# A change to a kernel

A Trainium2 kernel in Tile. Each change is traced through the code before it is run; then its result is given, and at the end why.

## The inputs

From the reference program:

~~~python
D_MODEL = 1024
BATCH = 1
SEQ = 128
DEPTH = 1
DEC_BATCH = 1
DEC_SEQ = 1024
PAST_LEN = 128
GRID_W = 64
HEAD_DIM = 64
WIDTH_A = D_MODEL // 2
N_HEADS_A = WIDTH_A // HEAD_DIM
WIN_R = 8
WIN_C = 16
WIDTH_B = D_MODEL // 4
N_GROUPS_B = 4
GROUP_B = WIDTH_B // N_GROUPS_B
WIDTH_C = D_MODEL // 4
POOL_WINDOWS = (2, 4, 8, 16)
GROUP_C = WIDTH_C // len(POOL_WINDOWS)
Q_BLOCK = 128
EPS = 1e-6
NEG_INF = -1e30
BASE_W = 4 * WIDTH_A + 2 * WIDTH_B + 2 * WIDTH_C
IN_WIDTH = BASE_W + 3 * D_MODEL
SPLIT_POINTS = (WIDTH_A, 2 * WIDTH_A, 3 * WIDTH_A, 4 * WIDTH_A,
                4 * WIDTH_A + WIDTH_B, 4 * WIDTH_A + 2 * WIDTH_B,
                4 * WIDTH_A + 2 * WIDTH_B + WIDTH_C, BASE_W,
                BASE_W + D_MODEL, BASE_W + 2 * D_MODEL)
kernel_name = 'hybrid_natten_fnet_pool_diffusion_step'
_drawn_inputs = setup_inputs
def setup_inputs(seed: int = 0) -> dict:
    key = jax.random.key(seed)
    ks = jax.random.split(key, 20)
    def nrm(k, shape, s):
        return jax.random.normal(k, shape, jnp.float32) * s
    return {
        'x_prompt': nrm(ks[0], (BATCH, SEQ, D_MODEL), 1.0),
        'x_sample': nrm(ks[1], (DEC_BATCH, DEC_SEQ, D_MODEL), 1.0),
        'cache_k': nrm(ks[2], (DEC_BATCH, DEPTH, N_HEADS_A, PAST_LEN, HEAD_DIM), 1.0),
        'cache_v': nrm(ks[3], (DEC_BATCH, DEPTH, N_HEADS_A, PAST_LEN, HEAD_DIM), 1.0),
        'c': nrm(ks[4], (DEC_BATCH, D_MODEL), 1.0),
        'c_ctx': nrm(ks[5], (D_MODEL,), 1.0),
        'norm_g': 1.0 + nrm(ks[6], (DEPTH, D_MODEL), 0.02),
        'w_ada': nrm(ks[7], (DEPTH, D_MODEL, 3 * D_MODEL), 0.5 * D_MODEL ** -0.5),
        'b_ada': nrm(ks[8], (DEPTH, 3 * D_MODEL), 0.01),
        'w_in': nrm(ks[9], (DEPTH, D_MODEL, IN_WIDTH), D_MODEL ** -0.5),
        'q_norm_g': 1.0 + nrm(ks[10], (DEPTH, HEAD_DIM), 0.02),
        'k_norm_g': 1.0 + nrm(ks[11], (DEPTH, HEAD_DIM), 0.02),
        'rpb': nrm(ks[12], (DEPTH, N_HEADS_A, 2 * WIN_R - 1, 2 * WIN_C - 1), 0.1),
        'w_fnet': nrm(ks[13], (DEPTH, WIDTH_B, WIDTH_B), WIDTH_B ** -0.5),
        'w_pool': nrm(ks[14], (DEPTH, len(POOL_WINDOWS), GROUP_C, GROUP_C), GROUP_C ** -0.5),
        'pool_scale': 1.0 + nrm(ks[15], (DEPTH, WIDTH_C), 0.02),
        'p_a': nrm(ks[16], (DEPTH, WIDTH_A, D_MODEL), WIDTH_A ** -0.5),
        'p_b': nrm(ks[17], (DEPTH, WIDTH_B, D_MODEL), WIDTH_B ** -0.5),
        'p_c': nrm(ks[18], (DEPTH, WIDTH_C, D_MODEL), WIDTH_C ** -0.5),
        'w_o': nrm(ks[19], (DEPTH, D_MODEL, D_MODEL), D_MODEL ** -0.5),
    }
def setup_inputs(seed=0):
    import zlib
    import numpy as np
    out = dict(_drawn_inputs(seed))
    spreads = {}
    factors = {'cache_k': 8.0,
     'cache_v': 7.521,
     'norm_g': 2.832,
     'b_ada': 4.419,
     'q_norm_g': 8.0,
     'k_norm_g': 2.739,
     'rpb': 8.0,
     'pool_scale': 8.0}
    for name, (base, spread) in spreads.items():
        noise = np.random.default_rng([zlib.crc32(name.encode()), seed]).standard_normal(out[name].shape)
        drawn = base * np.exp(spread * noise) if base else spread * noise
        out[name] = __import__('jax').numpy.asarray(drawn.astype(out[name].dtype))
    for name, factor in factors.items():
        out[name] = (out[name] * factor).astype(out[name].dtype)
    return out
~~~

## The kernel

This version passes the check below. Parts that the changes do not touch are left out, as marked.

~~~python
from contextlib import ExitStack
import ml_dtypes
import numpy as np
import concourse.bass as bass
import concourse.tile as tile
from concourse import mybir
from concourse.masks import make_identity
from concourse._compat import with_exitstack
F32 = mybir.dt.float32
F32R = mybir.dt.float32r
F16 = mybir.dt.float16
BF16 = mybir.dt.bfloat16
# ... lines 13 to 16 left out
P = 128
D = 1024
KT = 8
NS = 1024
NT = 1152
CH = 384
EPS = 1e-6
KC0 = (0, 8, 24, 32)
CTYPE = (0, 1, 1, 2)
CROT = (0, 1, 2, 0)
GC0 = (16, 8, 0)
UW = 1184
# ... lines 29 to 35 stand in the diff
                y_prompt, y_sample, new_k, new_v):
    nc = tc.nc
    V, S, G, T = nc.vector, nc.scalar, nc.gpsimd, nc.tensor
    pers = ctx.enter_context(tc.tile_pool(name="pers", bufs=1))
    wctx = ctx.enter_context(ExitStack())
    wp = wctx.enter_context(tc.tile_pool(name="wp", bufs=1))
    pctx = ctx.enter_context(ExitStack())
    dr = ctx.enter_context(tc.tile_pool(name="dr", bufs=1, space=bass.MemoryType.DRAM))
    BANKS = {}
    psum = {}
    def banks(name, **counts):
        pctx.close()
        psum["pool"] = pctx.enter_context(tc.tile_pool(name=name, bufs=1, space=bass.MemoryType.PSUM, reuse_waits="tile"))
        BANKS.clear()
        BANKS.update(counts)
    banks("psa", p1=3, s=1, pt=2, po=2)
    def bank(tag, name, shape=(P, 512), dt=F32):
        return psum["pool"].tile(list(shape), dt, tag=tag, name=name, bufs=BANKS[tag])
    def split_r(raw, name):
        n = raw.shape[-1]
        hi = olp.tile([P, 512], F32R, tag="oh", name=f"oh_{name}", bufs=4)
        lo = olp.tile([P, 512], F32R, tag="ol", name=f"ol_{name}", bufs=4)
        V.tensor_copy(hi[:, :n], raw)
        V.tensor_tensor(lo[:, :n], raw, hi[:, :n].bitcast(F32), op=ALU.subtract)
        return hi, lo
    def squares(pool, raws, name):
        ss = pool.tile([P, len(raws)], F32, tag="wss", name=f"wss_{name}", bufs=3)
        for i, r in enumerate(raws):
            square(pool, ss, r, i, name)
        return ss
    def square(pool, ss, r, i, name):
        n = r.shape[-1]
        jk = pool.tile([P, 1024], BF16, tag="wjk", name=f"wjk_{name}{i}", bufs=1)
        S.activation(jk[:, :n], r, AF.Square, scale=1.0 / 16384, accum_out=ss[:, i:i + 1])
    def pow2(x):
        V.tensor_scalar(x.bitcast(I32), x.bitcast(I32), 0x7F800000, None, op0=ALU.bitwise_and)
    def scale_root(pool, pk, name):
        sc_ = pool.tile([P, 3], F32, tag="wsc", name=f"wsc_{name}", bufs=6)
        V.reduce_sum(sc_[:, 2:3], pk, axis=AX.X)
        G.tensor_scalar(sc_[:, 2:3], sc_[:, 2:3], 1e-36, None, op0=ALU.max)
        G.tensor_tensor(sc_[:, 0:1], sc_[:, 2:3], mhalf[:, 0:1], op=ALU.pow)
        return sc_
    def scale_of(pool, ss, pk, name):
        T.matmul(pk, onesp, ss, start=True, stop=True)
        sc_ = scale_root(pool, pk, name)
        pow2(sc_[:, 0:1])
        return sc_
    def inverse_of(sc_):
        V.tensor_tensor(sc_[:, 1:2], sc_[:, 0:1], shs, op=ALU.mult)
        V.reciprocal(sc_[:, 1:2], sc_[:, 1:2])
# ... lines 86 to 92 stand in the diff
            n = src.shape[-1]
# ... lines 94 to 99 stand in the diff
            square(wp, ss, r, i, name)
            yield unit
        pk = bank("po", f"pw_{name}")[:, :len(raws)]
        T.matmul(pk, onesp, ss, start=True, stop=True)
        yield unit
        sc_ = unit["sc"] = scale_root(wp, pk, name)
        unit["inv"] = sc_[:, 1:2]
        yield unit
        pow2(sc_[:, 0:1])
        if "ready" in h_scale:
            inverse_of(sc_)
        yield unit
        for i, raw in enumerate(raws):
            n = raw.shape[-1]
            hi = wp.tile([P, WU], F16, tag="wh", name=f"wh_{name}{i}", bufs=8)
            lo = wp.tile([P, WU], F16, tag="wl", name=f"wl_{name}{i}", bufs=8)
            split16(hi[:, :n], lo[:, :n], raw, sc_)
            unit["w"].append((hi, lo))
            yield unit
    def prep_pair(p):
        return prep([w1[p, i] for i in range(4)], f"q{p}")
    def prep_m(m, name):
        return prep([w3[m][:, 0:512], w3[m][:, 512:1024]], name)
    def run(g, n=99):
        r = None
        for _ in range(n):
            x = next(g, None)
            if x is None:
                break
            r = x
        return r
    def mm3(out, lh, ll, rh, rl, first, last):
        T.matmul(out, lh, rh, start=first, stop=False)
        T.matmul(out, lh, rl, start=False, stop=False)
        T.matmul(out, ll, rh, start=False, stop=last)
    ident = pers.tile([P, P], F32, name="ident")
    make_identity(nc, ident)
    id16 = pers.tile([P, P], F16, name="id16")
    V.tensor_copy(id16, ident)
    ones8 = pers.tile([8, P], F32, name="ones8")
    G.memset(ones8, 1.0)
    onesp = pers.tile([P, P], F32, name="onesp")
    G.memset(onesp, 1.0)
    shs = pers.tile([P, 1], F32, name="shs")
    svb = pers.tile([P, 1], F32, name="svb")
    vrec = pers.tile([P, 4], F32, name="vrec")
# ... lines 146 to 151 stand in the diff
    gs = pers.tile([P, KT, 2], F32, name="gs")
    sh = pers.tile([P, KT, 2], F32, name="sh")
    qgb = pers.tile([P, 64], F32, name="qgb")
    kgb = pers.tile([P, 64], F32, name="kgb")
    qs_ = pers.tile([P, 8], F32, name="qs_")
    ks_ = pers.tile([P, 8], F32, name="ks_")
    kb_ = pers.tile([P, 8], F32, name="kb_")
    with tc.tile_pool(name="hp", bufs=1, side="right") as hp:
        hh, hl = [], []
        for i in range(2):
            hh.append(hp.tile([P, 4, NT], F16, name=f"hh{i}"))
            hl.append(hp.tile([P, 4, NT], F16, name=f"hl{i}"))
        def hk(z, k, a):
            return z[k // 4][:, k % 4, a]
        def m_step(pt, wu, c, k):
            a = slice(c * CH, (c + 1) * CH)
            hi, lo = wu["w"][k // 4]
            b = slice((k % 4) * P, (k % 4) * P + P)
            mm3(pt[:, :CH], hi[:, b], lo[:, b], hk(hh, k, a), hk(hl, k, a), k == 0, k == KT - 1)
        MORDER = (0, 1, 2, 8, 9, 4, 5, 3, 10, 11, 6, 7)
        munits = {}
        def m_ahead(i, c):
            if c == -1 and i + 2 < len(MORDER):
                munits[i + 2] = prep_m(MORDER[i + 2], f"m{i + 2}")
                run(munits[i + 2], 1)
            if i + 1 < len(MORDER) and c < 2:
                r = run(munits[i + 1], {-1: 2, 0: 3, 1: 9}[c])
                if c == 1:
                    munits[i + 1] = r
        def m_chunk(pt, wus, c):
            for k in range(KT):
                m_step(pt, wus, c, k)
        with tc.tile_pool(name="qkv", bufs=1) as qkv:
            def p1_mm(pt, t, wu, k, first, last):
                a = slice(t * P, (t + 1) * P)
                hi, lo = wu["w"][k // 2]
                b = slice((k % 2) * CH, (k % 2) * CH + CH)
                mm3(pt[:, :CH], hk(hh, k, a), hk(hl, k, a), hi[:, b], lo[:, b], first, last)
            def new_pair(p, wu):
                inv = wu["inv"]
                g = qkv.tile([P, 4, 64], F32, tag="grow", name=f"grow{p}", bufs=2)
                gs4 = qkv.tile([P, 4], F32, tag="gs4", name=f"gs4{p}", bufs=2)
                for i, (row, sc_) in enumerate(((qgb, qs_), (kgb, ks_))):
                    V.tensor_scalar(gs4[:, 2 * i:2 * i + 2], sc_[:, 2 * p:2 * p + 2], inv, None, op0=ALU.mult)
                    V.tensor_tensor(g[:, 2 * i:2 * i + 2], row.unsqueeze(1).to_broadcast([P, 2, 64]),
                                    gs4[:, 2 * i:2 * i + 2].unsqueeze(2).to_broadcast([P, 2, 64]), op=ALU.mult)
                f = qkv.tile([P, 4], F32, tag="vf", name=f"vf{p}", bufs=3)
                i8, sv, un, scv = (f[:, i:i + 1] for i in range(4))
                V.tensor_scalar(i8, inv, 0.125, None, op0=ALU.mult)
                V.tensor_tensor(sv, vrec[:, p:p + 1], inv, op=ALU.mult)
                V.tensor_tensor(sv, sv, svb, op=ALU.min)
                pow2(sv)
                V.reciprocal(un, sv)
                V.tensor_tensor(un, un, inv, op=ALU.mult)
                V.reciprocal(scv, un)
                v16 = qkv.tile([P, 9, 2, 2, 64], F16, tag="v16", name=f"v16{p}", bufs=2)
                return {"p": p, "g": g, "inv": inv, "i8": i8, "sv": sv, "un": un, "scv": scv, "v": v16, "toks": {},
                        "v16": v16.rearrange("p t h c d -> p t (h c d)")}
            steps = {"n": 0, "todo": {}, "pool": 0}
            def later(d, f, *a):
                steps["todo"].setdefault(steps["n"] + max(1, d), []).append((f, a))
            def tick():
                steps["n"] += 1
                for f, a in steps["todo"].pop(steps["n"], ()):
                    f(*a)
            def p1_done(c, t, pt, wait):
                p = c["p"]
                sq = qkv.tile([P, 256], F32, tag="sq", name=f"sq{p}_{t}", bufs=2)
                ss = qkv.tile([P, 4], F32, tag="ss", name=f"ss{p}_{t}", bufs=3)
                rs = qkv.tile([P, 4], F32, tag="rs", name=f"rs{p}_{t}", bufs=3)
                rg = qkv.tile([P, 4, 64], F32, tag="rg", name=f"rg{p}_{t}", bufs=3)
                tk = qkv.tile([P, 256], F32, tag="tk", name=f"tk{p}_{t}", bufs=3)
                t16 = qkv.tile([P, 4, 2, 64], F16, tag="tok", name=f"tok{p}_{t}", bufs=9)
                pv = pt[:, 256:384].rearrange("p (h d) -> p h d", h=2)
                tkv = tk.rearrange("p (g d) -> p g d", d=64)
                S.activation(sq, pt[:, :256], AF.Square, scale=c["i8"])
                S.activation(c["v"][:, t, :, 0, :], pv, AF.Copy, scale=c["sv"])
                if t == 8:
                    vo = qkv.tile([P, P], F32, tag="vo", name=f"vo{p}", bufs=1)
                    S.activation(vo, pt[:, 256:384], AF.Copy, scale=c["inv"])
                    nc.sync.dma_start(new_v[2 * p:2 * p + 2].rearrange("h t d -> t h d"), vo.rearrange("p (h d) -> p h d", h=2))
                def roots():
# ... lines 234 to 239 stand in the diff
                    V.tensor_tensor(tk, pt[:, :256], rg.rearrange("p g d -> p (g d)"), op=ALU.mult)
                    if t == 8:
                        nk = qkv.tile([P, 2, 64], F32, tag="nk", name=f"nk{p}", bufs=1)
                        G.tensor_tensor(nk, tkv[:, 2:4], kb_[:, 2 * p:2 * p + 2].unsqueeze(2).to_broadcast([P, 2, 64]), op=ALU.mult)
                        nc.sync.dma_start(new_k[2 * p:2 * p + 2].rearrange("h t d -> t h d"), nk)
                def first_part():
                    S.copy(t16[:, :, 0], tkv)
                def second_part():
                    V.tensor_tensor(t16[:, :, 1], tkv, t16[:, :, 0], op=ALU.subtract)
# ... lines 249 to 255 left out
            def p1_tiles(c, tiles, wu, tags, wait):
                p = c["p"]
                for t in tiles:
                    pt = bank(tags.get(t, "p1"), f"p1_{p}_{t}")
                    for k in range(KT):
                        p1_mm(pt, t, wu, k, k == 0, k == KT - 1)
                        tick()
                        if k == KT - 1:
                            p1_done(c, t, pt, wait)
                        yield
            man = ExitStack()
            man.enter_context(tc.manual_schedule())
            with tc.tile_pool(name="st", bufs=1) as st:
                sm = st.tile([44, P], F32, name="sm")
                nc.sync.dma_start(sm, smalls)
                nc.sync.dma_start(qgb, qgrow.to_broadcast([P, 64]))
                nc.sync.dma_start(kgb, kgrow.to_broadcast([P, 64]))
                wa = {}
                xt = {}
                def load_wa(i):
                    w = st.tile([P, 2, 512], F32, tag="wa", name=f"wa{i}", bufs=NWA)
# ... lines 277 to 283 stand in the diff
                T.transpose(pc[:, :44], sm, ident[:44, :44])
                V.tensor_copy(col, pc[:, :44])
                ex = st.tile([P, 16], F32, name="ex")
                S.activation(ex, col[:, 0:16], AF.Exp, scale=-1.0)
                V.tensor_scalar(ex, ex, 1.0, None, op0=ALU.add)
                V.reciprocal(ex, ex)
                V.tensor_tensor(sil[:, :, 0:2].rearrange("p k c -> p c k"), ex.rearrange("p (c k) -> p c k", c=2),
                                col[:, 0:16].rearrange("p (c k) -> p c k", c=2), op=ALU.mult)
                V.reduce_sum(pick, ident.rearrange("p (g c) -> p c g", g=4)[:, 0:2], axis=AX.X)
                xss = {}
                def xnorms(ts):
                    ss = xss[ts] = st.tile([P, 4], F32, tag="xss", name=f"xss{ts[0]}", bufs=2)
                    n = len(ts)
                    for i, t in enumerate(ts):
                        sq = st.tile([P, D], BF16, tag="xsq", name=f"xsq{t}", bufs=1)
                        S.activation(sq, xt[t], AF.Square, scale=1.0 / 32, accum_out=ss[:, i:i + 1])
                    G.tensor_scalar(ss[:, :n], ss[:, :n], EPS, None, op0=ALU.add)
                    G.tensor_tensor(ss[:, :n], ss[:, :n], mhalf[:, :n], op=ALU.pow)
                def xscale(ts):
                    for i, t in enumerate(ts):
# ... lines 304 to 318 stand in the diff
                    if j == 0:
                        pas[b] = bank("p1", f"pa{b}")
                    pa = pas[b]
                    for q in range(2):
                        k = 2 * j + q
                        g = 32 * (k % 4)
                        T.matmul(pa[g:g + 32], sil[:, k], wa[i][:, q], start=(k < 4), stop=(k >= 4), tile_position=(0, g))
                ars = {}
                def ada_row(b):
                    ars[b] = st.tile([P, 512], F32, tag="ar", name=f"ar{b}", bufs=1)
                    S.copy(ars[b], pas[b])
                def ada_end(b):
                    ar = ars[b]
                    pb = bank("po", f"pb{b}")
                    for j in range(4):
                        T.matmul(pb[:, 2 * j:2 * j + 2], ar[:, j * P:(j + 1) * P], pick, start=True, stop=True)
                    pbv = pb[:, :8].rearrange("p (j c) -> p j c", c=2)
                    kk = slice(2 * b, 2 * b + 2)
                    bsh = col[:, 24 + 2 * b:26 + 2 * b].unsqueeze(2).to_broadcast([P, 2, 2])
                    bsc = col[:, 32 + 2 * b:34 + 2 * b].unsqueeze(2).to_broadcast([P, 2, 2])
                    ng = col[:, 16 + 2 * b:18 + 2 * b].unsqueeze(2).to_broadcast([P, 2, 2])
                    V.tensor_tensor(sh[:, kk, :], pbv[:, 0:2], bsh, op=ALU.add)
                    V.tensor_tensor(gs[:, kk, :], pbv[:, 2:4], bsc, op=ALU.add)
                    V.tensor_scalar(gs[:, kk, :], gs[:, kk, :], 1.0, None, op0=ALU.add)
                    V.tensor_tensor(gs[:, kk, :], gs[:, kk, :], ng, op=ALU.mult)
                def scale_h():
                    ab = st.tile([P, 4], F32, name="ab")
                    V.tensor_reduce(ab[:, 0:1], gs.rearrange("p k c -> p (k c)"), axis=AX.X, op=ALU.max, apply_absolute_value=True)
# ... lines 347 to 358 stand in the diff
                    V.tensor_scalar(hm, pb2[:, :2], 1e-18, 1.0 / 8192, op0=ALU.max, op1=ALU.mult)
# ... lines 360 to 379 stand in the diff
                    pv = bank("po", "pvm")
                    T.transpose(pv[:4, :P], vm, ident)
                    vg = st.tile([4, 1], F32, name="vg")
                    V.tensor_reduce(vg, pv[:4, :P], axis=AX.X, op=ALU.max)
                    V.tensor_scalar(vg, vg, 1e-30, 1.0 / 8192, op0=ALU.max, op1=ALU.mult)
                    V.reciprocal(vg, vg)
                    vd = st.tile([4, 4], F32, name="vd")
                    V.tensor_scalar(vd, ident[:4, :4], vg, None, op0=ALU.mult)
                    pvs = bank("po", "pvs")
                    T.matmul(pvs[:, :4], ones8[:4], vd, start=True, stop=True)
                    V.tensor_copy(vrec, pvs[:, :4])
                def head_scales(kall):
                    km = st.tile([64, 8], F32, name="km")
                    V.tensor_reduce(km, kall.rearrange("p a h t -> p (a h) t"), axis=AX.X, op=ALU.max, apply_absolute_value=True)
                    gm = st.tile([8, 2], F32, name="gm")
                    V.tensor_reduce(gm[:, 0:1], kgb[:8, :], axis=AX.X, op=ALU.max, apply_absolute_value=True)
                    pkm = bank("po", "pkm")
                    T.transpose(pkm[:8, :64], km, ident[:64, :64])
                    V.tensor_reduce(gm[:, 1:2], pkm[:8, :64], axis=AX.X, op=ALU.max)
                    V.tensor_scalar(gm[:, 0:1], gm[:, 0:1], 8.0, 8192.0, op0=ALU.mult, op1=ALU.max)
                    V.tensor_tensor(gm[:, 0:1], gm[:, 0:1], gm[:, 1:2], op=ALU.max)
                    V.tensor_scalar(gm[:, 0:1], gm[:, 0:1], 1.0 / 8192, None, op0=ALU.mult)
                    kd = st.tile([8, 8], F32, name="kd")
                    V.tensor_scalar(kd, ident[:8, :8], gm[:, 0:1], None, op0=ALU.mult)
                    pks = bank("po", "pks")
                    T.matmul(pks[:, :8], ones8, kd, start=True, stop=True)
# ... lines 406 to 492 stand in the diff
            with tc.tile_pool(name="at", bufs=1, reuse_waits="tile") as at:
                mk = at.tile([P, 6, 12, 32], BF16, name="mk")
                def load_bias(c, hd):
                    p = c["p"]
                    g = at.tile([P, 1008], F32, tag="gt", name=f"gt{p}_{hd}", bufs=3)
                    src = bass.AP(tensor=rpbp.tensor, offset=(2 * p + hd) * 23 * 63,
                                  ap=[[63, 8], [1, 16], [1, 993]])
                    nc.sync.dma_start(g[:, :993], src)
                    c["gt"][hd] = g
                def pair_loads(c):
# ... lines 503 to 507 left out
                    ka = at.tile([P, 2, 1280], F16, tag="ka", name=f"ka{p}", bufs=2)
                    kb = at.tile([P, 2, 1280], F16, tag="kb", name=f"kb{p}", bufs=2)
                    c.update(kr=kr, vr=vr, ka=ka, kb=kb, q=[], bias={}, yt={}, vw=[], gt={})
                    load_bias(c, 0)
                def cached_k(c, hd):
                    p = c["p"]
                    kh = at.tile([P, P], F16, tag="kh", name=f"kh{p}{hd}", bufs=2)
                    kl = at.tile([P, P], F16, tag="kl", name=f"kl{p}{hd}", bufs=2)
                    f = ks_[:, 2 * p + hd:2 * p + hd + 1]
                    S.activation(kh, c["kr"][:, hd], AF.Copy, scale=f)
                    def rest():
                        V.scalar_tensor_tensor(kl, c["kr"][:, hd], f, kh, op0=ALU.mult, op1=ALU.subtract)
# ... lines 520 to 571 left out
                def windows(c):
                    for w in range(4):
                        t_ = at.tile([P, 4, 256], F16, tag="vw", name=f"vw{c['p']}_{w}", bufs=6)
                        for i in range(4):
                            r0 = (i % 2) * 64 + KC0[w]
                            nc.sync.dma_start(t_[i * 32:(i + 1) * 32], c["v16"][r0:r0 + 32, i // 2:8:2, :])
                        c["vw"].append(t_)
                def bias_tile(c, p, hd, rb, ct):
                    key = (hd, rb, ct)
                    if key not in c["bias"]:
                        b = at.tile([P, 16, 32], F32, tag="bias", name=f"bias{p}_{hd}_{rb}_{ct}", bufs=4)
# ... lines 583 to 586 left out
                        c0 = GC0[ct]
# ... lines 588 to 596 left out
                def stage_a(it):
# ... lines 598 to 611 left out
                    r0 = 0 if rb == 0 else 4
# ... lines 613 to 628 left out
                def stage_c(it):
# ... lines 630 to 633 left out
                    pts = it["pts"] = at.tile([P, 2, 512], F16, tag="pts", name=f"pts{tag}", bufs=2)
                    S.copy(pts[:, 0, :n], pt[:, :n])
                def stage_c2(it):
                    n, pts = it["n"], it["pts"]
                    V.tensor_tensor(pts[:, 1, :n], it["pt"][:, :n], pts[:, 0, :n], op=ALU.subtract)
                def stage_d(it):
# ... lines 640 to 645 left out
                    po = bank("po", f"po{tag}")
# ... lines 647 to 739 left out
                            gen = p1_tiles(c, (8, 5, 6, 7), wu0, {8: "pt", 5: "po", 6: "p1", 7: "p1"}, 8)
# ... lines 741 to 805 left out
        TW = dict(reuse_waits="tile")
# ... lines 807 to 820 left out
        with ExitStack() as bctx:
# ... lines 822 to 825 left out
            def p_raw(n, pool):
                br, m = PSEQ[n]
                c0, w = {"c": (6, 256), "b": (4, 256), "a": (0, 512)}[br]
                if pool is pf:
                    raw = pool.tile([P, 256], F32, name=f"or{n}")
                else:
                    raw = pool.tile([P, 512], F32, tag="or", name=f"or{n}", bufs=4)
# ... lines 833 to 842 left out
                V.scalar_tensor_tensor(dst, pz[:, :CH], wu["inv"], dst, op0=ALU.mult, op1=ALU.mult)
# ... lines 844 to 848 left out
            with ExitStack() as cctx:
# ... lines 850 to 863 left out
                def two(pool, src, shape, name, tag, lo_eng=V):
                    hi = pool.tile(shape, F32R, tag=tag + "h", name=name + "h", bufs=1)
                    lo = pool.tile(shape, F32R, tag=tag + "l", name=name + "l", bufs=1)
# ... lines 867 to 980 left out
                HALVES = dict(oe=(2, 256, dse, 256), ee=(3, 0, dce, 258), oo=(2, 256, dso, 256), eo=(2, 0, dco, 256))
# ... lines 982 to 1001 left out
                def over_channels(name, fh, fl):
                    nl, w0 = HALVES[name][:2]
# ... lines 1004 to 1013 left out
                def over_positions(name, ah, al):
                    nl, w0, const, ncol = HALVES[name]
# ... lines 1016 to 1081 left out
            olp = actx.enter_context(tc.tile_pool(name="olp", bufs=1, **TW))
# ... lines 1083 to 1089 left out
            PK = {"c": (2, 3), "b": (0, 1), "a": (0, 1, 2, 3)}
# ... lines 1091 to 1094 left out
            def p_chunk(n, c, pool):
                br, m = PSEQ[n]
                hi, lo = punits[n]
# ... lines 1098 to 1100 left out
                ks = PK[br]
# ... lines 1102 to 1113 left out
            def combos(k, q):
# ... lines 1115 to 1123 left out
                def first(n_, d):
# ... lines 1125 to 1157 left out
            with tc.tile_pool(name="gp", bufs=1, **TW) as gp:
# ... lines 1159 to 1231 left out
        w2 = w2ctx.enter_context(tc.tile_pool(name="w2", bufs=1, side="right", **TW))
        gw = w2ctx.enter_context(tc.tile_pool(name="gw", bufs=1, side="right", **TW))
# ... lines 1234 to 1236 left out
        def gate_load(n):
            pr, bi = units[n]
            br = "cba"[bi]
            raws = []
            for i in (0, 1):
                raw = w2.tile([P, 1024], F32, tag="rw", name=f"rw_{br}{pr}{i}", bufs=6)
# ... lines 1243 to 1252 left out
        def weights_gen(n):
# ... lines 1254 to 1258 left out
            def split_unit(raw, name):
                hi = gw.tile([P, 512], F16, tag="wgh", name=f"wgh_{name}", bufs=5)
                lo = gw.tile([P, 512], F16, tag="wgl", name=f"wgl_{name}", bufs=5)
# ... lines 1262 to 1283 left out
        with actx:
            with tc.tile_pool(name="pa", bufs=1, **TW) as pa_pool:
# ... lines 1286 to 1310 left out
        gx = ctx.enter_context(tc.tile_pool(name="gx", bufs=1, **TW))
# ... lines 1312 to 1316 left out
        def wo_unit(n, k, pool, bufs):
            hi = pool.tile([P, 512], F32R, tag="woh", name=f"woh{n}{k}", bufs=bufs)
            lo = pool.tile([P, 512], F32R, tag="wol", name=f"wol{n}{k}", bufs=bufs)
            raw = gx.tile([P, 512], F32, tag="wor", name=f"wor{n}{k}", bufs=4)
# ... lines 1321 to 1333 left out
        for n, (pr, bi) in enumerate(units):
            br = "cba"[bi]
            n_ = f"{br}{pr}"
            inv = gunits[n]["sc"][:, 1:2]
# ... lines 1338 to 1356 left out
            for i in range(7):
# ... lines 1358 to 1381 left out
                if i == 0:
                    p1 = cx(f"p1{n_}")
# ... lines 1384 to 1399 left out
    with tc.tile_pool(name="fo", bufs=1, side="right", **TW) as fo:
# ... lines 1401 to 1438 left out
def _constants():
    f8 = np.float64
    mask = np.full((P, 6, 12, 32), 1e30, np.float32)
    for rb in range(2):
        for ct, cb in ((0, 0), (1, 1), (2, 3)):
            for qr in range(8):
                r = rb * 8 + qr
                rs = min(max(r - 4, 0), 8)
# ... lines 1447 to 1481 left out
    return dict(masks=mask.reshape(P, -1).astype(ml_dtypes.bfloat16), dftch=dch.reshape(P, -1).astype(f), dce=dce.astype(f),
                dco=dco.astype(f), dso=dso.astype(f), dse=dse.astype(f), dpr=dpr.astype(f), poolw=pw_.astype(f),
                pooledge=pe.reshape(P, -1).astype(f))
# ... lines 1485 to 1497 left out
    wa = a["w_ada"][0].reshape(KT, P, 3, 4, 256)
# ... lines 1499 to 1521 left out
def kernel(**inputs):
# ... lines 1523 to 1530 left out
    for name in _INS:
        a = _np.ascontiguousarray(laid[name])
        arrays[f"in_{name}_dram"] = a
        args.append(nc.dram_tensor(f"in_{name}_dram", a.shape, _mybir.dt.from_np(a.dtype), kind="ExternalInput").ap())
    for i, (shape, dtype) in enumerate(_OUTS):
        dt = _mybir.dt.from_np(_np.dtype(dtype))
        args.append(nc.dram_tensor(f"out_{i}_dram", shape, dt, kind="ExternalOutput").ap())
# ... lines 1538 to 1542 left out
~~~

## The check

Each version is built for the chip and then run in the instruction-level simulator with its race detector on. The run must end, and the outputs must be finite and agree with the reference within bounds. A version can fail by a data race, a semaphore race, a deadlock, NaN or inf, wrong values, a read of memory that it has not written, or a refusal by the build. The simulator fills memory that was never written with NaN and refuses most reads of bytes that still belong to an earlier tile. Tile gives a tile its slot at its first write; tiles of one tag take their slots in the order in which the code first writes them, while other ready work may be reordered; a deadlock over slots is found when the kernel is built.

## Change 1, to the kernel above

~~~diff
--- before.py
+++ after.py
@@ -29,7 +29,8 @@
 UOFF = (8, 8 + 1024 + 16)
 WU = 768
 NR = 6
-NWA = 6
+NWA = 4
+NE = 5 * P
 @with_exitstack
 def mixer_layer(ctx: ExitStack, tc: tile.TileContext, xs, xp, smalls, qgrow, kgrow, bgate, wss, wgate, w1, w3, pw, wo,
                 kctx, vctx, rpbp, wfnet, wpool, masks, dftch, dce, dco, dso, dse, dpr, poolw, pooledge,
@@ -86,7 +87,7 @@
     def split16(hi, lo, raw, sc_):
         S.activation(hi, raw, AF.Copy, scale=sc_[:, 0:1])
         V.scalar_tensor_tensor(lo, raw, sc_[:, 0:1], hi, op0=ALU.mult, op1=ALU.subtract)
-    def prep(pieces, name):
+    def prep(pieces, name, halves=False):
         unit = {"w": []}
         raws = []
         for i, src in enumerate(pieces):
@@ -94,6 +95,9 @@
             raw = wp.tile([P, WU], F32, tag="wr", name=f"wr_{name}{i}", bufs=NR)
             nc.sync.dma_start(raw[:, :n], src)
             raws.append(raw[:, :n])
+            if halves and i == 1:
+                yield unit
+        unit["raws"] = raws
         yield unit
         ss = wp.tile([P, len(raws)], F32, tag="wss", name=f"wss_{name}", bufs=3)
         for i, r in enumerate(raws):
@@ -146,6 +150,8 @@
     h_scale = {}
     mhalf = pers.tile([P, 4], F32, name="mhalf")
     G.memset(mhalf, -0.5)
+    eighth = pers.tile([P, 1], F32, name="eighth")
+    G.memset(eighth, 0.125)
     col = pers.tile([P, 44], F32, name="col")
     sil = pers.tile([P, KT, 32], F32, name="sil")
     pick = pers.tile([P, 2], F32, name="pick")
@@ -234,6 +240,8 @@
                     V.reduce_sum(ss, sq.rearrange("p (g d) -> p g d", d=64), axis=AX.X)
                     G.tensor_scalar(rs, ss, EPS, None, op0=ALU.add)
                     G.tensor_tensor(rs, rs, mhalf, op=ALU.pow)
+                    if "gi" in c:
+                        G.tensor_scalar(rs, rs, c["gi"], None, op0=ALU.mult)
                     G.tensor_tensor(rg, c["g"], rs.unsqueeze(2).to_broadcast([P, 4, 64]), op=ALU.mult)
                     V.scalar_tensor_tensor(c["v"][:, t, :, 1, :], pv, c["sv"], c["v"][:, t, :, 0, :], op0=ALU.mult, op1=ALU.subtract)
                 def normed():
@@ -277,7 +285,7 @@
                     nc.sync.dma_start(w, wss[i // 4][:, 2 * (i % 4):2 * (i % 4) + 2])
                     wa[i] = w
                 def load_x(t):
-                    xt[t] = st.tile([P, D], F32, tag="xt", name=f"xt{t}", bufs=6)
+                    xt[t] = st.tile([P, D], F32, tag="xt", name=f"xt{t}", bufs=5)
                     nc.sync.dma_start(xt[t], xs[t * P:(t + 1) * P, :] if t < 8 else xp)
                 V.memset(sil, 0.0)
                 pc = bank("po", "pc")
@@ -304,15 +312,20 @@
                         V.tensor_scalar(xt[t], xt[t], xss[ts][:, i:i + 1], None, op0=ALU.mult)
                 early = 5
                 ebank = ["p1", "p1", "p1", "s", "pt"]
-                XG = ((0, 1, 2), (3, 4, 5), (6, 7, 8))
                 xT = st.tile([P, KT, NT], F32, name="xT")
-                def x_group(ts):
-                    n = len(ts) * P
-                    for k in range(KT):
-                        pt = bank(("s", "pt", "s")[k % 3], f"xt{k}_{ts[0]}")
-                        for i, t in enumerate(ts):
-                            T.transpose(pt[:, i * P:(i + 1) * P], xt[t][:, k * P:(k + 1) * P], ident)
-                        (V.tensor_copy if k % 2 == 0 else S.copy)(xT[:, k, ts[0] * P:ts[0] * P + n], pt[:, :n])
+                nx = [0]
+                def x_group(ts, tags):
+                    n = len(ts)
+                    kk = 2 if n == 2 else 1
+                    for k in range(0, KT, kk):
+                        pt = bank(tags[nx[0] % len(tags)], f"xt{k}_{ts[0]}")
+                        for j in range(kk):
+                            for i, t in enumerate(ts):
+                                o = (j * n + i) * P
+                                T.transpose(pt[:, o:o + P], xt[t][:, (k + j) * P:(k + j + 1) * P], ident)
+                        (V.tensor_copy if nx[0] % 2 == 0 else S.copy)(xT[:, k:k + kk, ts[0] * P:(ts[0] + n) * P],
+                                                                       pt[:, :kk * n * P].rearrange("p (a b) -> p a b", a=kk))
+                        nx[0] += 1
                 pas = {}
                 def ada_piece(i):
                     b, j = divmod(i, 4)
@@ -347,12 +360,14 @@
                     V.tensor_reduce(ab[:, 1:2], sh.rearrange("p k c -> p (k c)"), axis=AX.X, op=ALU.max, apply_absolute_value=True)
                     V.scalar_tensor_tensor(ab[:, 2:3], ab[:, 0:1], 32.0, ab[:, 1:2], op0=ALU.mult, op1=ALU.add)
                     V.scalar_tensor_tensor(ab[:, 3:4], ab[:, 1:2], 31.0, ab[:, 2:3], op0=ALU.mult, op1=ALU.add)
+                    yield
                     pb = bank("po", "pbd")
                     T.transpose(pb[:2, :P], ab[:, 2:4], ident)
                     m1 = st.tile([2, 1], F32, name="m1h")
                     V.tensor_reduce(m1, pb[:2, :P], axis=AX.X, op=ALU.max)
                     md = st.tile([2, 2], F32, name="mdh")
                     V.tensor_scalar(md, ident[:2, :2], m1, None, op0=ALU.mult)
+                    yield
                     pb2 = bank("po", "pbs")
                     T.matmul(pb2[:, :2], ones8[:2], md, start=True, stop=True)
                     hm = st.tile([P, 2], F32, name="hm")
@@ -360,20 +375,49 @@
                     V.reciprocal(shs, hm[:, 0:1])
                     pow2(shs)
                     h_scale["ready"] = 1
-                    return hm
-                def v_bound(hm):
                     V.tensor_scalar(svb, hm[:, 1:2], shs, 4096.0, op0=ALU.mult, op1=ALU.mult)
                     V.reciprocal(svb, svb)
-                def h_full(k, eng):
-                    for a, c in ((slice(0, NS), 1), (slice(NS, NT), 0)):
-                        if eng is S:
-                            S.activation(xT[:, k, a], xT[:, k, a], AF.Identity, bias=sh[:, k, c:c + 1], scale=gs[:, k, c:c + 1])
-                        else:
-                            V.tensor_scalar(xT[:, k, a], xT[:, k, a], gs[:, k, c:c + 1], sh[:, k, c:c + 1], op0=ALU.mult, op1=ALU.add)
-                def make_h(k):
-                    a = slice(0, NT)
-                    S.activation(hk(hh, k, a), xT[:, k], AF.Copy, scale=shs)
-                    V.scalar_tensor_tensor(hk(hl, k, a), xT[:, k], shs, hk(hh, k, a), op0=ALU.mult, op1=ALU.subtract)
+                def wide(z):
+                    return z.rearrange("p a b -> p (a b)").bitcast(F32R)
+                EV = [(wide(hh[1]), wide(hl[1])), (wide(hh[0]), wide(hl[0]))]
+                def ek(k):
+                    a = slice((k % 3) * NE, (k % 3 + 1) * NE)
+                    return [z[:, a] for z in EV[(k // 3) % 2]]
+                def h_part(k, a, c, eng=V):
+                    if eng is S:
+                        S.activation(xT[:, k, a], xT[:, k, a], AF.Identity, bias=sh[:, k, c:c + 1], scale=gs[:, k, c:c + 1])
+                    else:
+                        V.tensor_scalar(xT[:, k, a], xT[:, k, a], gs[:, k, c:c + 1], sh[:, k, c:c + 1], op0=ALU.mult, op1=ALU.add)
+                def h_early(ks):
+                    for k in ks:
+                        h_part(k, slice(0, NE), 1)
+                        S.copy(ek(k)[0], xT[:, k, :NE])
+                    for k in ks:
+                        hi, lo = ek(k)
+                        V.tensor_tensor(lo, xT[:, k, :NE], hi.bitcast(F32), op=ALU.subtract)
+                def h_late(k, eng):
+                    h_part(k, slice(NE, NS), 1, eng)
+                    h_part(k, slice(NS, NT), 0, eng)
+                def make_h(k, a):
+                    S.activation(hk(hh, k, a), xT[:, k, a], AF.Copy, scale=shs)
+                    V.scalar_tensor_tensor(hk(hl, k, a), xT[:, k, a], shs, hk(hh, k, a), op0=ALU.mult, op1=ALU.subtract)
+                wr_ = {}
+                def w_split(i, raw):
+                    hi = st.tile([P, WU], F32R, tag="wrh", name=f"wrh{i}", bufs=2)
+                    lo = st.tile([P, WU], F32R, tag="wrl", name=f"wrl{i}", bufs=2)
+                    S.copy(hi, raw)
+                    V.tensor_tensor(lo, raw, hi.bitcast(F32), op=ALU.subtract)
+                    wr_[i] = hi, lo
+                def p1_r(pt, t, k, first, last):
+                    eh, el = ek(k)
+                    a = slice(t * P, (t + 1) * P)
+                    b = slice((k % 2) * CH, (k % 2) * CH + CH)
+                    hi, lo = wr_[k // 2]
+                    mm3(pt[:, :CH], eh[:, a], el[:, a], hi[:, b], lo[:, b], first, last)
+                def block(b):
+                    for k in (2 * b, 2 * b + 1):
+                        for t in range(early):
+                            p1_r(pts[t], t, k, k == 0, k == KT - 1)
                 def v_scales(vall):
                     vm = st.tile([P, 4], F32, name="vm")
                     V.tensor_reduce(vm, vall, axis=AX.X, op=ALU.max, apply_absolute_value=True)
@@ -406,87 +450,94 @@
                     V.tensor_scalar(qs_, pks[:, :8], -0.125, None, op0=ALU.mult)
                     V.reciprocal(ks_, pks[:, :8])
                     V.tensor_copy(kb_, pks[:, :8])
-                prep0 = prep_pair(0)
-                wu0 = None
-                for what in ("w0", "w1", 0, 1, 2, "w2", "w3", 3, 4, 5, "w4", "w5", "w6", "w7", 6, 7, 8, "w8", "w9", "w10", "w11"):
-                    load_x(what) if isinstance(what, int) else load_wa(int(what[1:]))
-                run(prep0, 1)
-                for i in range(12, 16):
-                    load_wa(i)
+                prep0 = prep([w1[0, i] for i in range(4)], "q0", True)
+                for what in ("w0", "w1", 0, 1, "w2", "w3", 2, 3, 4, "r", "w4", "w5", "w6", "w7", "r", 5, 6, "w8", "w9", "w10", "w11",
+                             7, 8, "w12", "w13", "w14", "w15"):
+                    if isinstance(what, int):
+                        load_x(what)
+                    elif what == "r":
+                        r0 = run(prep0, 1)
+                    else:
+                        load_wa(int(what[1:]))
+                raws = r0["raws"]
                 kall = st.tile([64, 4, 2, P], F32, tag="wa", name="kall", bufs=NWA)
                 nc.sync.dma_start(kall, kctx[:, 0:64].rearrange("a p h t -> p a h t"))
                 vall = st.tile([P, 4, P], F32, tag="wa", name="vall", bufs=NWA)
                 nc.sync.dma_start(vall, vctx[:, :, 0:P].rearrange("a p d -> p a d"))
-                ada_piece(0)
-                ada_piece(1)
-                xnorms(XG[0])
-                xscale(XG[0])
-                ada_piece(2)
-                ada_piece(3)
+                def norm(ts):
+                    xnorms(ts)
+                    xscale(ts)
+                def ada(*ps):
+                    for i in ps:
+                        ada_piece(i)
+                free = ("pt", "s", "p1")
+                ada(0, 1)
+                norm((0, 1))
+                ada(2, 3)
                 ada_row(0)
-                x_group(XG[0])
+                x_group((0, 1), free)
                 ada_end(0)
-                xnorms(XG[1])
-                xscale(XG[1])
-                ada_piece(4)
-                ada_piece(5)
-                x_group(XG[1])
-                ada_piece(6)
-                ada_piece(7)
+                norm((2, 3, 4))
+                x_group((2, 3, 4), free)
+                w_split(0, raws[0])
+                h_early((0, 1))
+                ada(4, 5, 6, 7)
                 ada_row(1)
-                xnorms(XG[2])
+                pts = [bank(ebank[t], f"p1_0_{t}") for t in range(early)]
+                block(0)
                 ada_end(1)
-                ada_piece(8)
-                xscale(XG[2])
-                x_group(XG[2])
-                for i in (9, 10, 11):
-                    ada_piece(i)
-                for k in range(4):
-                    h_full(k, (S, V)[k % 2])
+                w_split(1, raws[1])
+                h_early((2, 3))
+                norm((5, 6))
+                ada(8, 9)
+                block(1)
+                ada(10, 11)
                 ada_row(2)
+                x_group((5, 6), ("po",))
                 ada_end(2)
-                run(prep0, 4)
-                h_full(4, V)
-                h_full(5, V)
-                ada_piece(12)
+                w_split(2, raws[2])
+                h_early((4, 5))
+                norm((7, 8))
+                run(prep0, 5)
+                ada(12, 13)
+                block(2)
+                ada(14, 15)
+                ada_row(3)
                 run(prep0, 1)
-                ada_piece(13)
+                x_group((7, 8), ("po",))
+                for k in range(6):
+                    h_late(k, (S, V)[k % 2])
+                ada_end(3)
+                w_split(3, raws[3])
+                h_early((6, 7))
                 run(prep0, 1)
-                ada_piece(14)
-                run(prep0, 3)
-                ada_piece(15)
-                ada_row(3)
-                ada_end(3)
-                hm = scale_h()
-                wu0 = wu = run(prep0, 2)
-                make_h(0)
-                inverse_of(wu["sc"])
-                c0 = None
-                pts = [bank(ebank[t], f"p1_0_{t}") for t in range(early)]
-                for k in range(6):
-                    for t in range(early):
-                        p1_mm(pts[t], t, wu, k, k == 0, False)
-                    if k == 0:
-                        make_h(1)
-                        h_full(6, V)
-                    if k == 1:
-                        make_h(2)
-                        h_full(7, S)
-                    if k + 2 < KT and k > 1:
-                        make_h(k + 1)
-                    if k == 2:
-                        v_bound(hm)
-                        head_scales(kall)
-                    if k == 3:
-                        v_scales(vall)
-                    if k == 5:
-                        make_h(7)
-                        c0 = new_pair(0, wu)
+                sc = scale_h()
+                next(sc)
                 for t in range(early):
                     for k in (6, 7):
-                        p1_mm(pts[t], t, wu, k, False, k == KT - 1)
-                        tick()
-                    p1_done(c0, t, pts[t], 8)
+                        p1_r(pts[t], t, k, False, k == KT - 1)
+                    if t == 1:
+                        next(sc)
+                    if t == 3:
+                        next(sc, None)
+                h_late(6, S)
+                h_late(7, V)
+                wu0 = wu = run(prep0, 4)
+                inverse_of(wu["sc"])
+                head_scales(kall)
+                v_scales(vall)
+                c0 = new_pair(0, wu)
+                gi = pers.tile([P, 1], F32, name="gi")
+                V.reciprocal(gi, wu["inv"])
+                c0e = dict(c0, gi=gi, i8=eighth, sv=c0["scv"])
+                for k in range(KT):
+                    make_h(k, slice(NE, NT))
+                for t in range(early):
+                    tick()
+                    tick()
+                    p1_done(c0e, t, pts[t], 8)
+                for k in range(KT):
+                    make_h(k, slice(0, NE))
             yT_d = dr.tile([4, P, NT], F32, name="yT_d")
             u_d = dr.tile([4, P, NT], F32, name="u_d")
             za_d = dr.tile([4, P, NT], F32, name="za_d")
~~~

### Trace

1. The diff, in order.
 - Constants: `NWA` 6 to 4, new `NE = 640`.
 - `prep` gains `halves`, an extra yield after piece 1, and `unit["raws"]`.
 - New `eighth` in `pers`, a [P,1] F32 tile memset on GpSimd.
 - `p1_done`'s roots: optional `G.tensor_scalar` on `rs` by `c["gi"]`.
 - Tag `xt` drops from 6 to 5 slots.
 - `x_group` takes a tag list and packs two k per bank for two-tile groups; PSUM tags `pt`, `s`, `p1`, `po`.
 - `scale_h` becomes a generator; `v_bound` is folded in.
 - New F32R views `EV` over `hh`/`hl`, with `ek`, `h_early`, `h_late`, a ranged `make_h`, `w_split` (tags `wrh`, `wrl`, 2 each), `p1_r` and `block`.
 - The driver is rewritten: early tiles `pts` are opened after ada group 1, and ada groups 2 and 3 run among the blocks.

2. Load queue. The sync order is w0 w1 x0 x1 w2 w3 x2 x3 x4 r w4..w7 r x5 x6 w8..w11 x7 x8 w12..w15 kall vall. With four `wa` slots, w4 waits for piece 0, which needs only w0. w8 waits for piece 4, and piece 4 needs w4. With five `xt` slots, x5 waits for the transposes of x0, in `x_group((0, 1), free)`, which needs only x0 and x1. x7 waits for x2, read by `x_group((2, 3, 4), free)`. w12 waits for piece 8. The queue forms no cycle by itself, but everything from w12 on depends on piece 8 being able to run.

3. `prep` yields. The first "r" loads pieces 0 and 1 and stops at the new yield. The second loads pieces 2 and 3, sets `unit["raws"]` and yields. `r0["raws"]` therefore exists, with four pieces of 768 columns, and `w_split`'s [P, 768] tiles match. Closed by `unit["raws"] = raws`.

4. Views. `hh[i]` holds 4 × 1152 = 4608 F16 per partition, 9216 bytes, or 2304 F32R. `ek` reaches 3 × 640 = 1920, inside. k=0,1,2 go to `hh[1]`/`hl[1]`, k=3,4,5 to `hh[0]`/`hl[0]`, and k=6,7 come back to slots 0 and 1 of `hh[1]`/`hl[1]`. Does k=6 overwrite live k=0? `h_early((6, 7))` is written after `block(0)`, the last reader of k=0 and 1, so Tile records a write after read. `make_h` is traced after every `p1_r`, so its overwrites come after as well.

5. SBUF. `wa` loses 2 × 4096 bytes and `xt` loses 4096; `wrh` and `wrl` add 4 × 3072 = 12288. The net in `st` is zero. `eighth` and `gi` are tiny.

6. Scaling of early tiles. An early `pt` is plain h·w, whereas the old one was h·w/inv. `i8=eighth` replaces 0.125·inv. `scv = 1/un` and `un = inv/sv`, so `scv = sv/inv`, which is the right factor on plain v. `g` carries `inv`, and `rs` times `gi = 1/inv` cancels it. These numbers close.

7. PSUM tags. `banks("psa", p1=3, s=1, pt=2, po=2)` gives eight banks, three of them for `p1`. The users of `p1` in first-write order must be listed.
 - `ada(0, 1)`: `pas[b] = bank("p1", f"pa{b}")` at j=0 makes pa0, live until `ada_row(0)`.
 - `x_group((0, 1), free)`: four tiles, nx 0..3, tags pt, s, p1, pt. The p1 tile is drained by its copy.
 - `x_group((2, 3, 4), free)`: eight tiles, nx 4..11, tags s, p1, pt, s, p1, pt, s, p1. Each is drained by its copy.
 - `ada(4, 5, 6, 7)`: pa1, drained by `ada_row(1)`.
 - `pts`: `ebank = ["p1", "p1", "p1", "s", "pt"]`, so pts[0], pts[1] and pts[2] are `p1`, first written in `block(0)`.
 - `ada(8, 9)`: divmod(8, 4) is (2, 0), so pa2 is another `p1` tile.
 - `ada(12, 13)`: pa3, again `p1`.
 Before `block(0)` every earlier `p1` tile has been drained, so `block(0)` can take its banks, and it takes all three.

8. Can pa2 get a slot? It needs pts[0], pts[1] or pts[2] to be released. Each of those accumulates k=0..7: `p1_r(pts[t], t, k, k == 0, k == KT - 1)` in blocks 0 to 2, then k=6,7 in the last loop. The final reads are in `p1_done(c0e, t, pts[t], 8)` and the steps it schedules. A release depends on all accessors, so no `p1` slot frees before those reads.

9. Does that release depend on pa2? `block(2)` uses `ek(4)` and `ek(5)`, filled by `h_early((4, 5))`, whose `h_part` reads `gs[:, k, 1]` and `sh[:, k, 1]` for k=4,5. These are written by `ada_end(2)` with `kk = slice(4, 6)`, from `ars[2]`, which is `S.copy(ars[b], pas[b])` of pa2. So pa2 → `ada_end(2)` → `h_early((4, 5))` → `block(2)` → last k → `p1_done` → release of pts[0] → pa2. This is a closed cycle of true data dependencies. The PE order, with piece 8 written before `block(1)`, closes it again, since the region is under `tc.manual_schedule()`.

10. Could reordering avoid it? pa2 would have to be first written before one of pts[0..2]. Tiles of one tag are first written in code order, and `block(0)` stands before `ada(8, 9)`. The region is also under `tc.manual_schedule()`. Could pa2 land in another tag? `ada_piece` keeps `bank("p1", ...)`; the diff leaves that line alone, and `banks` is not called again in the printed driver before this point. In the old order all sixteen pieces and `ada_row(3)` stood before the `pts` tiles, so the old use of three banks never overlapped. The suspicion holds.

11. Remaining places. `x_group((5, 6), ("po",))` and `(7, 8)` use two `po` banks in turn with `ada_end`; each tile is drained by its copy or V reads, so no hold there. `x_group`'s two-tile group writes 4 × 128 = 512 F32, exactly one 2 KiB bank. The three `scale_h` steps are advanced at t=0 (by `next(sc)` before the loop), t==1 and t==3, and end before `inverse_of`, which needs `shs`. `G.tensor_scalar` on `rs` with `gi` has only SBUF operands, which suits an engine without PSUM access.

12. Weighing. Views, scaling, space and load order close. The fault is the `p1` tag: three banks, held by pts[0..2] from `block(0)` on, and a fourth tile pa2 that their completion needs. It is met on every schedule that respects first-write order, and slot deadlocks are found when the kernel is built, before any value is computed. The forecast is a deadlock over PSUM slots at `ada_piece(8)`.

Verdict before the run: it deadlocks (chance of passing: 3 in 100).

### Result

The version deadlocked.

~~~text
DeadlockException: Deadlock detected!
Tile pa2_375 (needed by I-376, InstMatmult from kernel.py::338) is waiting for a slot of tag 'p1' of pool 'psa' (bufs=3); all of that tag's slots are held by p1_0_0_312, p1_0_1_313, p1_0_2_314.
Tile wa12_174 (needed by I-175, InstDMACopy from kernel.py::285) is waiting for a slot of tag 'wa' of pool 'st' (bufs=4); all of that tag's slots are held by wa10_166, wa11_168, wa8_162, wa9_164.
If the tiles on a line above must be live at the same time, raise bufs= for their tag or give some of them another tag.
  line 1589, in kernel: with _tile.TileContext(nc) as tc:
~~~

## Trying a fix

Steps 7 to 9 found this fault. The message's `pa2_375` waits for tag `p1` (bufs=3), held by `p1_0_0_312`, `p1_0_1_313` and `p1_0_2_314`; `wa12_174`, behind `wa8_162` to `wa11_168`, only follows. The spare `pt` bank beside pts[4] can hold pa2, then pa3.

~~~diff
--- before.py
+++ after.py
@@ -331,5 +331,5 @@
                     b, j = divmod(i, 4)
                     if j == 0:
-                        pas[b] = bank("p1", f"pa{b}")
+                        pas[b] = bank("p1" if b < 2 else "pt", f"pa{b}")
                     pa = pas[b]
                     for q in range(2):
~~~

From `block(0)` on, pts[4] holds one of two `pt` banks and no printed line takes the other before the early tiles' last matmuls. Then pa2 fills it, `ada_row(2)` drains it, and pa3 follows until `ada_row(3)`. Piece 8 can run, so w12 gets its slot. The bank count stays eight. The risk is a fault hidden behind the deadlock, in the overlapping F32R views or in the left-out steps after `p1_done`; the dependencies traced there close, so a pass is likelier. Chance of passing: 76 in 100.

The patched version was refused by the build.

~~~text
DOES NOT COMPILE: [INTERNAL_ERROR] [NCC_INLA001] Unhandled exception with message: === BIR verification failed ===
Reason: Instruction output is consumed by FP32r matmult I-317 but is not rounded to FP32r
Instruction: I-706
Opcode: Activation
Instruction Source: (Activation: I-706)Source Kernel "kernel:"File "kernel.py",line 402
Output index: 0
Argument AP:
Access Pattern: [[4608,128],[1,512]]
Offset: 640
Memory Location: {hh1_99}@SB<0,210912>(128x9216)#Internal DebugInfo: <hh1_99||[128, 4, 1152]>
[cut]
~~~

### A second try, on top of the first

The first fault is gone: the message names no slot, and a refusal that the deadlock hid now shows. I-706, the Activation of `make_h`, writes 512 elements at offset 640 of `hh1_99`. FP32r matmul I-317 reads that same memory location, so the build demands that the write be rounded to FP32r, although it comes after the matmul. The change's `wide` line sets this off: `EV` views the F16 tiles `hh` and `hl` as F32R, giving both kinds of writer one location. Step 4 checked sizes and order only. The repair must give the early operands tiles of their own without new space. F32R tiles under the same tags supply that: 3 × 640 × 4 = 7680 bytes, inside the 9216 of each slot, for all four tiles.

~~~diff
--- before.py
+++ after.py
@@ -164,8 +164,10 @@
     kb_ = pers.tile([P, 8], F32, name="kb_")
     with tc.tile_pool(name="hp", bufs=1, side="right") as hp:
-        hh, hl = [], []
+        hh, hl, eh_, el_ = [], [], [], []
         for i in range(2):
-            hh.append(hp.tile([P, 4, NT], F16, name=f"hh{i}"))
-            hl.append(hp.tile([P, 4, NT], F16, name=f"hl{i}"))
+            eh_.append(hp.tile([P, 3 * NE], F32R, tag=f"hh{i}", name=f"eh{i}", bufs=1))
+            el_.append(hp.tile([P, 3 * NE], F32R, tag=f"hl{i}", name=f"el{i}", bufs=1))
+            hh.append(hp.tile([P, 4, NT], F16, tag=f"hh{i}", name=f"hh{i}", bufs=1))
+            hl.append(hp.tile([P, 4, NT], F16, tag=f"hl{i}", name=f"hl{i}", bufs=1))
         def hk(z, k, a):
             return z[k // 4][:, k % 4, a]
@@ -378,7 +380,5 @@
                     V.tensor_scalar(svb, hm[:, 1:2], shs, 4096.0, op0=ALU.mult, op1=ALU.mult)
                     V.reciprocal(svb, svb)
-                def wide(z):
-                    return z.rearrange("p a b -> p (a b)").bitcast(F32R)
-                EV = [(wide(hh[1]), wide(hl[1])), (wide(hh[0]), wide(hl[0]))]
+                EV = [(eh_[1], el_[1]), (eh_[0], el_[0])]
                 def ek(k):
                     a = slice((k % 3) * NE, (k % 3 + 1) * NE)
~~~

Every write into an `eh` or `el` tile now has an F32R output, and every write into `hh` or `hl` lands in a tile that no FP32r matmul reads. Space is unchanged. The new risk is four one-slot tags: the first `make_h` write must wait for all `p1_r` reads of the early tile. Those reads need no `hh` value, so no cycle forms. Left-out lines and numerical agreement remain untested, yet a pass is the likelier outcome. Chance of passing: 77 in 100.

The patched version passed the check.

The pass shows both faults gone for the check, although the patched version was not run on a chip. The patch cures them and keeps the early tiles. The `pt` line was run alone in the first try and was refused by the build; the tile edits were not run without the `pt` line, so alone they are not shown to pass. The F16 writes still reuse bytes of the same slots after the matmuls; the tile edits meet the build's rule by giving the two kinds of data tiles of their own. They give up a finer overlap: a first write into `hh` or `hl` now waits for the whole early tile in its slot, and no longer only for shared bytes.

## Why change 1 failed

A tag's slots go to tiles in the code order of their first writes, and none frees before its tile's last use: the check's text and step 8 give this. Before the change, all sixteen pieces and `ada_row(3)` stood before `pts`, so the accumulators never shared `p1` with a live `pa` tile.

The second fault has its own rule, from the build's message: an Activation output that an FP32r matmul consumes has to be rounded to FP32r. The refusal shows that a later F16 write to the same tile falls under it, even where the order is right. Before the change, the printed lines read `hh` and `hl` only as F16. Tiles that share a tag's slot but have names of their own are not joined in this way, as the pass shows.

On a chip. The build stops while the instructions are being ordered, so no program exists and nothing reaches a chip.

The trace in hindsight. Steps 7 to 9 decided it, and step 2 saw that everything from w12 on depends on piece 8. The sum in step 5 holds: `wa` and `xt` give up 12288 bytes per partition in `st`, and `wrh` and `wrl` add 12288.

The deadlock settles the doubt of step 10 about reordering: none rescued pa2. Step 12 is wrong that the views close. Step 4 counted their bytes and their order rightly and named the later writes of `make_h`, but did not ask whether F16 writes may share a tile that an FP32r matmul reads, and the build refused the views. The scaling of step 6 was run in the patched version, and its values agreed within bounds.

To carry over. When tiles such as accumulators are opened earlier or held longer than before, count the slots of their tag against every later first write of that tag that happens before they are released, and check whether their completion needs one of those later tiles. When a tile is viewed as F32R for a matmul, check every other write into that tile, later ones included.
